# A change to a kernel

A Trainium2 kernel in raw Bass. Each change is traced through the code before it is run; then its result is given, and at the end why.

## The inputs

From the reference program:

~~~python
D_MODEL = 1024
BATCH = 1
SEQ = 256
DEPTH = 2
MEM_LEN = 256
N_EVEN = (DEPTH + 1) // 2
N_ODD = DEPTH // 2
EPS = 1e-6
NEG_INF = -1e30
A_GROUPS = 4
A_CH = 128
A_WIDTH = A_GROUPS * A_CH
A_CHUNK = 128
B_HEADS = 8
B_KV_HEADS = 2
B_Q_PER_KV = B_HEADS // B_KV_HEADS
B_HEAD_DIM = 64
B_WIDTH = B_HEADS * B_HEAD_DIM
B_KV_WIDTH = B_KV_HEADS * B_HEAD_DIM
B_HALF_WINDOW = 128
B_BLOCK = 128
EVEN_IN = 2 * A_WIDTH + B_WIDTH + 2 * B_KV_WIDTH
EVEN_OUT = A_WIDTH + B_WIDTH
C_PAIRS = ((128, 1), (512, 4), (2048, 16))
C_GROUPS = len(C_PAIRS)
C_HEADS = 8
C_HEAD_DIM = 128
C_WIDTH = C_HEADS * C_HEAD_DIM
C_BLOCK = 64
ODD_IN = C_GROUPS * 3 * C_WIDTH
REL_BUCKETS = 32
REL_MAX_DIST = 1024
REL_HEADS = 8
X_HEADS = 4
X_HEAD_DIM = 128
X_WIDTH = X_HEADS * X_HEAD_DIM
MOE_GROUPS = 4
MOE_EPG = 4
MOE_TOP_K = 2
D_EXPERT = 512
kernel_name = 'hybrid_sgu_swa_dilated_hmoe_encoder'
~~~

The reference program's inputs, by name, type and shape:

~~~text
x: float32 [1, 256, 1024]
mem: float32 [1, 256, 1024]
ln_mix: float32 [2, 1024]
ln_cross: float32 [2, 1024]
ln_mem: float32 [2, 1024]
ln_ffn: float32 [2, 1024]
ln_final: float32 [1024]
rel_table: float32 [32, 8]
even_w_in: float32 [1, 1024, 1792]
even_w_out: float32 [1, 1024, 1024]
sgu_ln_g: float32 [1, 512]
sgu_ln_b: float32 [1, 512]
sgu_w: float32 [1, 4, 128, 128]
sgu_b: float32 [1, 4, 128]
attn_sink: float32 [1, 8]
odd_w_in: float32 [1, 1024, 9216]
odd_w_out: float32 [1, 1024, 1024]
xq_w: float32 [2, 1024, 512]
xkv_w: float32 [2, 1024, 1024]
xo_w: float32 [2, 512, 1024]
router_group_w: float32 [2, 1024, 4]
router_group_b: float32 [2, 4]
router_expert_w: float32 [2, 1024, 4, 4]
router_expert_b: float32 [2, 4, 4]
expert_w_gate: float32 [2, 4, 4, 1024, 512]
expert_w_up: float32 [2, 4, 4, 1024, 512]
expert_w_down: float32 [2, 4, 4, 512, 1024]
~~~

## The kernel

This version passes the check below. Parts that the changes do not touch are left out, as marked.

~~~python
from contextlib import ExitStack
import numpy as np
import concourse.bass as bass
from concourse import mybir
F32 = mybir.dt.float32
I32 = mybir.dt.int32
ALU = mybir.AluOpType
ACT = mybir.ActivationFunctionType
AX = mybir.AxisListType
P = 128
D = 1024
SEQ = 256
MEM = 256
DEPTH = 2
TILES = SEQ // P
CH = D // P
# ... lines 17 to 25 left out
CG = len(C_PAIRS)
X_HEADS = 4
BUCKETS = 32
MAX_DIST = 1024
GROUPS = 4
EPG = 4
NR = GROUPS + GROUPS * EPG
FE = 512
FC = FE // P
EXPERTS = GROUPS * EPG
SLOTS = 64
SHARE = SLOTS // TILES
DUOS = EXPERTS // 2
# ... lines 39 to 45 stand in the diff
MAGIC = float(0x5F3759DF - 0x400000 - 0x40000000)
def bucket(rel):
    half = BUCKETS // 2
    exact = half // 2
# ... lines 50 to 52 left out
    else:
        b = min(exact + int(np.log(n / exact) / np.log(MAX_DIST / exact) * (half - exact)), half - 1)
    return b + (half if rel > 0 else 0)
def bias_selectors():
    e = np.zeros((BUCKETS + 1, 1 + CG, SPAN), np.float32)
    for i in range(SPAN):
# ... lines 59 to 61 left out
        for m, ok in enumerate(allowed):
# ... lines 63 to 77 left out
def encoder(nc, x, mem, norm_gains, ln_final, rel_table, even_w_in, even_w_out,
# ... lines 79 to 81 left out
    with ExitStack() as ctx:
        def sb(name, shape, dt=F32):
            return ctx.enter_context(nc.sbuf_tensor(name, shape, dt))
        def sem(name):
            return ctx.enter_context(nc.semaphore(name))
        ring = sb("ring", [P, RING, SLOT])
        h = sb("h", [P, TILES, D])
        nrm = sb("nrm", [P, TILES, CH, P])
        late_slot = sb("late", [P, SLOT])
# ... lines 91 to 98 left out
        gmem, gmix, gcross, gffn, gtok = (gains[:, i] for i in range(5))
# ... lines 100 to 121 left out
        scratch = sb("scratch", [P, SCRATCH])
# ... lines 123 to 126 left out
        class Area:
            def __init__(self):
                self.at = 0
            def take(self, n):
                self.at += n
                assert self.at <= SCRATCH
                return scratch[:, self.at - n:self.at]
# ... lines 134 to 136 left out
        q4 = a.take(4 * SEQ).rearrange("p (b s) -> p b s", b=4)
        prob = nrm.rearrange("p t c q -> p (t c q)").rearrange("p (n t k) -> p n t k", n=4, t=2)
        probT = a.take(4 * 2 * 256).rearrange("p (n b q) -> p n b q", n=4, b=2)
        yT = a.take(8 * SEQ).rearrange("p (j s) -> p j s", j=8)
        mT1 = a.take(CH * MEM).rearrange("p (c m) -> p c m", c=CH)
        tbias = a.take(B_HEADS * 384).rearrange("p (h x) -> p h x", h=B_HEADS)
        va = a.take(TILES * A_WIDTH).rearrange("p (t c) -> p t c", t=TILES)
        uT = a.take(A_GROUPS * SEQ).rearrange("p (g s) -> p g s", g=A_GROUPS)
        kTe = a.take(2 * SEQ).rearrange("p (n s) -> p n s", n=2)
        ve = a.take(SEQ).rearrange("p (t c) -> p t c", t=TILES)
        sguw = a.take(4 * P).rearrange("p (g q) -> p g q", g=4)
        wsT = a.take(4 * P).rearrange("p (g q) -> p g q", g=4)
        lng = a.take(A_WIDTH)
        lnb = a.take(A_WIDTH)
        sgub = a.take(4 * P).rearrange("p (g q) -> p g q", g=4)
        mem_rows = scratch[:, 0:TILES * D].rearrange("p (t d) -> p t d", t=TILES)
        rbc1 = scratch[:, TILES * D:TILES * D + SEQ]
        mT0 = two_of(tbias)[:, 0:CH * MEM].rearrange("p (c m) -> p c m", c=CH)
        vec = yT
        sel33 = va
        a = Area()
        hb = a.take(2 * CG * REACH).rearrange("p (n g x) -> p n g x", n=2, g=CG)
# ... lines 159 to 202 stand in the diff
        biasd = nc.dram_tensor("bias_rows", [(1 + CG) * B_HEADS * SPAN], F32, kind="Internal").ap()
        landed = [sem(f"weights_landed{i}") for i in range(RING)]
        ring_used = sem("ring_slots_used")
# ... lines 206 to 211 stand in the diff
        down_half = sem("left_columns_of_last_down_matrices_landed")
        mem_in = sem("mem_loaded")
        x_in = sem("x_loaded")
# ... lines 215 to 275 left out
        gate_ps = sem("gate_products_in_psum")
        silu_sb = sem("silu_in_sbuf")
        up_ps = sem("up_products_in_psum")
        hid_sb = sem("hidden_rows_ready")
        hT_ps = sem("hidden_transposed")
# ... lines 281 to 286 left out
        SECOND = ("sel", "parts", "tokens", "gate_in", "up_in", "down_in", "gate_ps", "up_ps", "silu", "hid",
                  "hT_ps", "hT_sb", "y_ps", "y_sb", "proj", "step")
        second = [{n: sem(f"second_pass{l}_{n}") for n in SECOND} for l in range(DEPTH)]
# ... lines 290 to 294 left out
        MATRICES = 3 * EXPERTS
        PRODUCTS = [("gate", 0), ("up", 0)]
        for q in range(DUOS - 2):
            PRODUCTS += [("gate", q + 1), ("down", q), ("up", q + 1)]
        PRODUCTS += [("gate", DUOS - 1), ("up", DUOS - 1), ("down", DUOS - 2), ("down", DUOS - 1)]
        PLACE = {p: 2 * n for n, p in enumerate(PRODUCTS)}
# ... lines 301 to 307 stand in the diff
        W_XO1 = W_XQ1 + 1
        W_MOE1 = W_XO1 + 1
        W_MOE = [W_MOE0, W_MOE1]
# ... lines 311 to 315 left out
        QUARTERS = 4
        PARTS.update({n + RING + i: QUARTERS for n in W_MOE for i in range(RING)})
        landed_at, level = [], [0] * RING
        for i in range(W_MOE1 + MATRICES - len(HELD)):
# ... lines 320 to 323 left out
        def ring_index(l, m):
            return None if m in HELD else W_MOE[l] + m - sum(m > n for n in HELD)
        def matrix(l, m):
            return HELD[m][0] if m in HELD else slot(ring_index(l, m))
        def matrix_in(eng, l, m):
            if m in HELD:
                eng.wait_ge(HELD[m][1], 16 * (l + 1))
# ... lines 331 to 343 left out
        def number_moe(l):
            number(f"router{l}", *["v1b"] * (l == 0), f"pos{l}", *[f"gather{l}0{j}" for j in range(4)])
            for q in range(DUOS):
                g, half = divmod(q, 2)
# ... lines 348 to 362 left out
        def pbank(name):
            return bank[6 + k_of(name) % 2]
# ... lines 365 to 368 left out
        def piece_in(eng, name, rounds=0):
            eng.wait_ge(piece_ready, k_of(name) + 1 + rounds * 2)
# ... lines 371 to 404 left out
        def _(sp):
            def load(n, dst, src, turns=0):
                if n >= RING:
                    sp.wait_ge(ring_used, n - RING + 1 + turns * RING)
                sp.dma_start(dst, src).then_inc(landed[n % RING], 16)
# ... lines 410 to 435 left out
            def experts(l):
                weights = {"gate": expert_w_gate, "up": expert_w_up, "down": expert_w_down}
                def rows_of(m):
                    kind, q = PRODUCTS[m // 2]
                    src, e = weights[kind], 2 * q + m % 2
                    return src[l, e // EPG, e % EPG].rearrange("(p c) n -> p (c n)", p=P)
                def load_expert(l, m, behind):
                    if behind in (0, 2, 4):
                        for n in range(QUARTERS):
                            if n < QUARTERS - 1:
                                sp.wait_ge(quarter_used, (QUARTERS - 1) * (3 * l + behind // 2) + n + 1)
                            else:
                                sp.wait_ge((gate_ps, up_ps, gate_ps)[behind // 2], l * DUOS + (1, 1, 2)[behind // 2])
                            cols = slice(n * SLOT // QUARTERS, (n + 1) * SLOT // QUARTERS)
                            for i in (m, m + 1):
                                k = ring_index(l, i)
                                sp.dma_start(matrix(l, i)[:, cols], rows_of(i)[:, cols]).then_inc(landed[k % RING], 16)
                    elif behind not in (1, 3, 5):
                        load(ring_index(l, m), matrix(l, m), rows_of(m))
                if l == 0:
# ... lines 456 to 464 stand in the diff
                        sp.dma_start(late_slot[:, :], rows_of(LATE)).then_inc(late_in, 16)
                    if m not in HELD:
                        load_expert(l, m, ring_index(l, m) - W_MOE[l] - RING)
                def by_half(m, n):
                    w = rows_of(m)
                    if m < MATRICES - 2:
                        cut = slice(n * SLOT // 2, (n + 1) * SLOT // 2)
                        return matrix(l, m)[:, cut], w[:, cut]
                    cut = slice(n * 512, (n + 1) * 512)
                    return (v.rearrange("p (c n) -> p c n", c=FC)[:, :, cut] for v in (matrix(l, m), w))
                for pair, first in ((MATRICES - 6, up_half), (MATRICES - 4, next_half), (MATRICES - 2, down_half)):
                    if pair == MATRICES - 2:
                        second_pass(l)
                    for n in range(2):
                        for m in (pair, pair + 1):
# ... lines 480 to 482 left out
                            dst, src = by_half(m, n)
                            sp.dma_start(dst, src).then_inc(landed[k % RING] if n else first, 16)
            def second_pass(l):
# ... lines 486 to 488 left out
                def w(src, e):
                    flat = src.rearrange("l g e d f -> (l g e d f)")
                    at = sp.snap(e * (D * FE) + l * EXPERTS * D * FE)
                    return flat[bass.ds(at, D * FE)].rearrange("(p n) -> p n", p=P)
                with sp.If(flag > 0):
                    sp.wait_ge(gate_ps, l * DUOS + DUOS // 2 + 1)
                    with sp.Fori(0, EXPERTS) as e:
                        for k in range(2):
                            sp.wait_ge(s["sel"], e * 2 + k + 1)
                            sp.dma_start(wa, w(expert_w_gate, e)).then_inc(s["gate_in"], 16)
                            sp.dma_start(wb, w(expert_w_up, e)).then_inc(s["up_in"], 16)
                            sp.wait_ge(s["gate_ps"], e * 2 + k + 1)
                            sp.dma_start(wa, w(expert_w_down, e)).then_inc(s["down_in"], 16)
                    sp.wait_ge(s["y_ps"], 2 * EXPERTS)
            cross(0)
            experts(0)
            def head_weights(hd, n, turns=0):
                w = odd_w_in[0].rearrange("(c p) (g w n) -> p c g w n", c=CH, g=CG, w=3)
                hd = worked_out(hd)
                for which in range(3):
                    if n + which >= RING:
                        sp.wait_ge(ring_used, n + which - RING + 1 + turns * RING)
                    dst = slot(n + which)[:, 0:CH * CG * P].rearrange("p (c g e) -> p c g e", c=CH, g=CG)
                    for g in range(CG):
                        sp.dma_start(dst[:, :, g, :], w[:, :, g, which, bass.ds(hd, P)]).then_inc(landed[(n + which) % RING], 16)
# ... lines 514 to 519 left out
            sp.wait_ge(up_ps, DUOS)
# ... lines 521 to 536 left out
            for i in range(4):
                t, f = divmod(i, 2)
                sp.wait_ge(fin_set, i + 1)
                sp.dma_start(out[0, t * P:(t + 1) * P, f * 512:(f + 1) * 512],
                             nrm[:, t, 4 * f:4 * f + 4].rearrange("p c q -> p (c q)")).then_inc(out_done, 16)
# ... lines 542 to 565 left out
        def evacuate_filler(eng, is_act, name):
# ... lines 567 to 574 left out
            elif name in ("v1a", "v1b"):
                t = "ab".index(name[2])
                evacuate(eng, is_act, name, xv[1][:, t, :], scale=root("m", t))
        def evacuate_norm(eng, is_act, name):
# ... lines 579 to 582 left out
            for j in range(4):
# ... lines 584 to 586 left out
                if j < 2:
                    piece_in(eng, k)
                else:
                    eng.wait_ge(norm_ps, 2 * NORM_SEQ[name] + j - 1)
                b = pbank(k) if j < 2 else bank[2 + j]
                for i in range(2):
                    c = 2 * j + i
                    for gain, dst in NORMS[name][1]:
                        src = b[:, i * SEQ:(i + 1) * SEQ]
                        if name == "1":
                            last = nc.vector.scalar_tensor_tensor(out=dst[:, c, :], in0=src, scalar=gain[:, c:c + 1],
                                                                  in1=rbc1, op0=ALU.mult, op1=ALU.mult)
                        elif name == "4" and is_act:
                            last = nc.scalar.activation(classes(dst[:, c, :]), by_class(src), ACT.Copy, scale=gain[:, c:c + 1])
                        elif name == "4":
                            last = nc.vector.tensor_scalar(classes(dst[:, c, :]), by_class(src), gain[:, c:c + 1], None, ALU.mult)
                        elif is_act:
                            last = nc.scalar.activation(dst[:, c, :], src, ACT.Copy, scale=gain[:, c:c + 1])
                        else:
                            last = nc.vector.tensor_scalar(dst[:, c, :], src, gain[:, c:c + 1], None, ALU.mult)
                last.then_inc(evac[k % 2] if j < 2 else norm_sb[j - 2], 1)
        def rows(t):
# ... lines 609 to 616 stand in the diff
        def expert_rows(half, i, t):
            to, at = SHARE * (2 * half + i), SLOTS * i + SHARE * t
            return ysb[to:to + SHARE, t, :], banks[at:at + SHARE, 3:5, :].rearrange("p b n -> p (b n)")
# ... lines 620 to 625 left out
        def evacuate(eng, is_act, name, dst, src=None, func=None, scale=None):
            if by_act(name) != is_act:
                return
            piece_in(eng, name)
            src = pbank(name)[:, :] if src is None else src
            if is_act:
                if scale is not None:
                    eng.wait_ge(rstd_set, 1)
                nc.scalar.activation(dst, src, func or ACT.Copy, scale=1.0 if scale is None else scale).then_inc(evac[PIECES[name] % 2], 1)
            elif scale is None:
                nc.vector.tensor_copy(dst, src).then_inc(evac[PIECES[name] % 2], 1)
            else:
                nc.vector.tensor_scalar(dst, src, scale, None, ALU.mult).then_inc(evac[PIECES[name] % 2], 1)
        def evacuate_keys(eng, is_act, name, dst):
            if is_act:
                return
            piece_in(eng, name)
            nc.vector.tensor_tensor(dst, pbank(name).rearrange("p (b s) -> p b s", b=2),
# ... lines 644 to 662 left out
        def odd_piece_out(eng, is_act, m, turns, par):
# ... lines 664 to 678 left out
            else:
                last = nc.scalar.activation(ov[:, par, kind - 3, :], b[:, 0:CG * P], ACT.Copy,
                                            scale=class_roots[:, kind - 3:kind - 2])
            last.then_inc(evac[k % 2], 1)
        @block.scalar
        def _(act):
# ... lines 685 to 690 left out
            def norm(name, middle=lambda: None):
# ... lines 692 to 697 left out
                if name in "47":
                    for n in range(3):
                        t, f = by_columns(n)
                        cols = slice(f * 512, (f + 1) * 512)
# ... lines 702 to 708 left out
                def rows_for_gathers(t):
                    return nc.scalar.activation(nrm[:, t].rearrange("p c q -> p q c"),
                                                src[:, t, :].rearrange("p (q c) -> p q c", c=CH), ACT.Copy,
                                                scale=root(name, t))
# ... lines 713 to 766 left out
            def experts(l):
# ... lines 768 to 772 left out
                    evacuate_filler(act, True, "v1b")
                def gathered(g, j):
                    k = PIECES[f"gather{l}{g}{j}"]
# ... lines 776 to 783 stand in the diff
                def silu_of(q):
# ... lines 785 to 792 stand in the diff
                def rows_out(q):
                    act.wait_ge(y_ps, l * DUOS + q + 1)
                    for i in range(2):
                        dst, src = expert_rows(q % 2, i, 0)
                        last = copy(dst, src)
                    last.then_inc(y_act, 1)
                silu_of(0)
                for q in range(DUOS - 1):
                    g, half = divmod(q, 2)
# ... lines 802 to 804 left out
                    if half == 0:
                        k = PIECES[f"selT{l}{g}"]
                        piece_in(act, k)
                        copy(two(scat), pbank(k)[:, 0:SEQ]).then_inc(evac[k % 2], 1)
                    if q == DUOS - 2:
                        second_pass(l, flag)
                    if half == 0 and g + 1 < GROUPS:
# ... lines 812 to 815 left out
                    if half == 0 and g + 1 < GROUPS:
# ... lines 817 to 829 left out
            def second_pass(l, flag):
                s = second[l]
                with act.If(flag > 0):
                    act.wait_ge(hid_sb, (l + 1) * DUOS - 1)
# ... lines 834 to 840 stand in the diff
            act.wait_ge(vec_ps, 1)
            for m in range(1 + CG):
                last = copy(two(vec[0:B_HEADS])[:, m * SPAN:(m + 1) * SPAN], bank[m][0:B_HEADS, :])
# ... lines 844 to 878 left out
            def o_pT_out(i, turns=0):
                for b in range(2):
                    act.wait_ge(o_pT_ps, 2 * i + b + 1 + turns * 4)
                    copy(opT[:, b, :], bank[2 + b][:, :]).then_inc(o_pT_sb, 1)
# ... lines 883 to 904 left out
        def _(pool):
# ... lines 906 to 918 left out
            for l in range(DEPTH):
# ... lines 920 to 923 left out
                pool.dma_start(rb[:, l, 0:GROUPS], router_group_b[l].partition_broadcast(P)).then_inc(router_in, 16)
# ... lines 925 to 929 left out
        def _(pe):
# ... lines 931 to 938 left out
            def mm(dst, lhsT, rhs, start, stop):
                return giving_back(nc.tensor.matmul(dst, lhsT, rhs, start=start, stop=stop))
            def flip(dst, src):
                return giving_back(nc.tensor.transpose(dst, src, ident))
# ... lines 943 to 1230 left out
            def experts(l, name):
# ... lines 1232 to 1235 left out
                for t in range(TILES):
                    for c in range(CH):
                        normed(None if t else name, c)
                        last = mm(pbank(k)[:, t * NR:(t + 1) * NR], nT[:, c, t * P:(t + 1) * P], rw[:, l, c, :],
# ... lines 1240 to 1247 left out
                b = pbank(k)
                both = mask.rearrange("p t g e -> p (t g e)")
                mm(b[:, 0:TILES * EXPERTS], earlier, both, True, True)
                mm(b[:, TILES * EXPERTS:2 * TILES * EXPERTS], ones, both, True, True).then_inc(piece_ready, 1)
                def gather(g, j):
                    k = f"gather{l}{g}{j}"
                    pe.wait_ge(nrm_set, l + 1)
                    pe.wait_ge(sel_set, GROUPS * l + g + 1)
                    piece_free(pe, k)
# ... lines 1257 to 1270 stand in the diff
                    t, f = divmod(i, 2)
                    if i == 0:
                        pe.wait_ge(y_act, of_duo(l, 2 * g + 2))
                        pe.wait_ge(y_dve, of_duo(l, 2 * g + 2))
                        piece_out(pe, f"selT{l}{g}")
                    piece_free(pe, k)
                    nc.tensor.matmul(pbank(k)[:, :], scat[:, t, :], ysb[:, t, f * 512:(f + 1) * 512], start=True,
                                     stop=True).then_inc(piece_ready, 1)
                def hidden_flips(q):
                    x = l * DUOS + q
                    pe.wait_ge(hid_sb, x + 1)
                    if x:
                        pe.wait_ge(hT_sb, x)
                    for c in range(FC):
                        last = flip(bank[2][:, c * P:(c + 1) * P], hid[:, c, :])
                    last.then_inc(hT_ps, 1)
                def products(kind, q, flipped=None):
                    m = PLACE[kind, q]
                    b, ready = {"gate": (bank[0], gate_ps), "up": (bank[1], up_ps)}[kind]
                    halved = m == PLACE["up", DUOS - 1]
                    if halved:
                        pe.wait_ge(up_half, 32 * (l + 1))
# ... lines 1293 to 1300 stand in the diff
                        if c == CH // 2:
                            if halved:
                                matrix_in(pe, l, m)
                                matrix_in(pe, l, m + 1)
# ... lines 1305 to 1311 stand in the diff
                            if m in (0, 2, 4) and i == 1 and c in (1, 3, 5):
                                last.then_inc(quarter_used, 1)
                    last.then_inc(ready, 1)
                    if m + 1 not in HELD:
                        slots_read()
                def down_part(q, f, c, to, src):
                    m = PLACE["down", q]
                    for i in range(2):
                        w = matrix(l, m + i).rearrange("p (c n) -> p c n", c=FC)
                        last = mm(bank[to[f]][SLOTS * i:SLOTS * (i + 1), :], src[:, c, SLOTS * i:SLOTS * (i + 1)],
                                  w[:, c, f * 512:(f + 1) * 512], c == 0, c == FC - 1)
                        if f == 1 and c == FC - 1 and i == 0:
                            last.then_inc(ring_used, 1)
                    return last
                def down_products(q, flipped=None):
                    m = PLACE["down", q]
# ... lines 1328 to 1337 left out
                    for c in range(FC):
                        if c == FC // 2:
# ... lines 1340 to 1364 left out
                if l:
                    pe.wait_ge(silu_sb, l * DUOS)
                products("gate", 0)
                if l:
                    pe.wait_ge(hid_sb, l * DUOS)
                products("up", 0)
                for q in range(DUOS - 1):
                    x = l * DUOS + q
                    g, half = divmod(q, 2)
# ... lines 1374 to 1389 left out
                    pe.wait_ge(silu_sb, x + 1)
# ... lines 1391 to 1394 left out
                    if q < DUOS - 2:
                        down_products(q)
                        pe.wait_ge(hid_sb, x + 1)
                        products("up", q + 1)
                    else:
                        pe.wait_ge(hid_sb, x + 1)
# ... lines 1401 to 1411 left out
            def second_pass(l, flag):
                s = second[l]
                with pe.If(flag > 0):
                    pe.wait_ge(silu_sb, (l + 1) * DUOS - 1)
                    pe.wait_ge(hid_sb, (l + 1) * DUOS - 1)
                    pe.wait_ge(hT_sb, (l + 1) * DUOS - 2)
                    with pe.Fori(0, EXPERTS) as e:
                        for k in range(2):
                            pe.wait_ge(s["sel"], e * 2 + k + 1)
# ... lines 1421 to 1428 left out
                            last.then_inc(s["gate_ps"], 1)
# ... lines 1430 to 1432 left out
                            last.then_inc(s["up_ps"], 1)
                            pe.wait_ge(s["hid"], e * 2 + k + 1)
                            for c in range(FC):
                                last = flip(bank[2][:, c * P:(c + 1) * P], hidr[:, c, :])
                            last.then_inc(s["hT_ps"], 1)
# ... lines 1438 to 1449 left out
                    pe.wait_ge(s["step"], 8 * EXPERTS)
# ... lines 1451 to 1554 left out
        def _(dve):
# ... lines 1556 to 1561 left out
            def rsqrt(rst, tiles):
                cols = [slice(t, t + 1) for t in tiles]
# ... lines 1564 to 1584 left out
            def add_rows(l, g, i):
# ... lines 1586 to 1589 left out
                v.tensor_tensor(r, pbank(k)[:, :], r, ALU.add).then_inc(evac[k % 2], 1)
            def norm(name, middle=lambda: None):
# ... lines 1592 to 1622 left out
                def spread_out(dst):
                    dve.wait_ge(rbc_ps, SPREAD[name] + 1)
                    b = spread_bank(name)[:, 0:SEQ]
                    (v.tensor_copy(classes(dst), by_class(b)) if name == "4" else v.tensor_copy(dst, b)).then_inc(rbc_sb, 1)
# ... lines 1627 to 1638 left out
                if name == "7":
# ... lines 1640 to 1643 left out
                    for t in range(TILES):
                        for f in range(2):
                            cols = slice(f * 512, (f + 1) * 512)
                            v.scalar_tensor_tensor(out=rows(t)[:, cols], in0=src[:, t, cols], scalar=rst[:, t:t + 1],
                                                   in1=lnf[:, cols], op0=ALU.mult, op1=ALU.mult).then_inc(fin_set, 1)
# ... lines 1649 to 1807 left out
            def route(l):
# ... lines 1809 to 1811 left out
                for t in range(TILES):
                    last = v.scalar_tensor_tensor(out=lg[:, t], in0=pbank(k)[:, t * NR:(t + 1) * NR],
# ... lines 1814 to 1817 left out
                places = rank.rearrange("p (t n e) -> p t n e", t=TILES, e=EPG)
                step(v.tensor_scalar(oh, places[:, :, 0, :], 0.0, None, ALU.is_equal))
                def chosen(dst, place, op):
                    for t in range(TILES):
                        last = v.scalar_tensor_tensor(out=dst[:, t], in0=places[:, t, 1:1 + GROUPS, :], scalar=place,
                                                      in1=oh[:, t].unsqueeze(2).to_broadcast([P, GROUPS, EPG]),
                                                      op0=op, op1=ALU.mult)
                    return last
                chosen(mask, 1.5, ALU.is_lt).then_inc(mask_set, 1)
                glog, elog = lg[:, :, 0:GROUPS], lg[:, :, GROUPS:NR]
                step(v.tensor_reduce(gm, glog, AX.X, ALU.max))
                v.tensor_tensor(gd, glog, per_token(gm, 4), ALU.subtract).then_inc(r_in, 1)
                chosen(first, 0.0, ALU.is_equal)
                step(chosen(runner, 1.0, ALU.is_equal))
                for best, of in ((m1, first), (m2, runner)):
                    for t in range(TILES):
                        last = v.tensor_tensor_reduce(spare[:, t].rearrange("p g e -> p (g e)"), elog[:, t],
# ... lines 1835 to 1841 left out
                k = f"pos{l}"
                piece_in(dve, k)
                step(v.scalar_tensor_tensor(out=key.rearrange("p t g e -> p t (g e)"),
# ... lines 1845 to 1852 stand in the diff
                                    ALU.is_equal).then_inc(sel_set, 1)
                selectors_of(0)
                v.tensor_reduce(most, pbank(k)[:, 32:64], AX.X, ALU.max).then_inc(evac[PIECES[k] % 2], 1)
                selectors_of(1)
                piece_out(dve, k)
                step(v.tensor_scalar(most, most, SHARE + 0.5, None, ALU.is_gt))
                v.tensor_copy(ovf[:, l:l + 1], most).then_inc(ovf_set, 1)
# ... lines 1860 to 1867 left out
                for t in range(TILES):
                    last = v.tensor_scalar(gates[:, t], first[:, t], w1[:, t:t + 1], None, ALU.mult)
                step(last)
                for t in range(TILES):
                    last = v.scalar_tensor_tensor(out=gates[:, t], in0=runner[:, t], scalar=w2[:, t:t + 1], in1=gates[:, t],
                                                  op0=ALU.mult, op1=ALU.add)
                step(last)
                for j in (0, 2):
                    k = PIECES[f"gather{l}0{j}"]
# ... lines 1877 to 1893 stand in the diff
                    x = l * DUOS + q
                    dve.wait_ge(up_ps, x + 1)
                    dve.wait_ge(silu_sb, x + 1)
# ... lines 1897 to 1903 stand in the diff
                    if q == DUOS // 2:
                        dve.wait_ge(ovf_set, l + 1)
# ... lines 1906 to 1911 stand in the diff
                    if q == DUOS - 2:
                        second_pass(l, flag)
                        hidden(q + 1)
# ... lines 1915 to 1917 left out
                    for i in range(2):
                        dst, src = expert_rows(half, i, 1)
                        last = v.tensor_scalar(dst, src, 1.0, None, ALU.mult)
                    last.then_inc(y_dve, 1)
                    if half == 0 and g + 1 < GROUPS:
# ... lines 1923 to 1931 left out
            def second_pass(l, flag):
                s = second[l]
                with dve.If(flag > 0):
                    piece_in(dve, f"selT{l}{GROUPS - 1}")
                    with dve.Fori(0, EXPERTS) as e:
                        for k in range(2):
                            v.tensor_scalar(kcur, key.rearrange("p t g e -> p t (g e)")[:, :, bass.ds(e, 1)].rearrange("p t o -> p (t o)"), 1.0, None, ALU.mult)
                            v.tensor_scalar(gcur, gates.rearrange("p t g e -> p t (g e)")[:, :, bass.ds(e, 1)].rearrange("p t o -> p (t o)"), 1.0, None, ALU.mult).then_inc(s["step"], 1)
                            dve.wait_ge(s["step"], e * 8 + 4 * k + 1)
                            v.tensor_scalar(selr, slotno, float(SHARE), kcur[:, k:k + 1], ALU.add, ALU.is_equal).then_inc(s["step"], 1)
                            dve.wait_ge(s["step"], e * 8 + 4 * k + 2)
                            v.tensor_scalar(gselr, selr, gcur[:, k:k + 1], None, ALU.mult).then_inc(s["sel"], 1)
                            dve.wait_ge(s["parts"], e * 2 + k + 1)
                            v.tensor_copy(scatr, bank[0][:, 0:P])
                            for c in range(CH):
                                last = v.tensor_scalar(xrest[:, c, :], bank[2 + c // 4][:, (c % 4) * P:(c % 4 + 1) * P],
                                                       gtok[:, l, c:c + 1], None, ALU.mult)
                            last.then_inc(s["tokens"], 1)
# ... lines 1950 to 1956 stand in the diff
                            last.then_inc(s["y_sb"], 1)
                            dve.wait_ge(s["proj"], e * 2 + k + 1)
                            for f in range(2):
# ... lines 1960 to 2014 left out
          "router_group_w", "router_group_b", "router_expert_w", "router_expert_b",
          "expert_w_gate", "expert_w_up", "expert_w_down"]
# ... lines 2017 to 2023 stand in the diff
    for name in INPUTS + list(shaped):
        a = np.ascontiguousarray(inputs[name] if name in inputs else shaped[name])
        arrays[name + "_in"] = a
        args.append(nc.dram_tensor(name + "_in", a.shape, mybir.dt.from_np(a.dtype), kind="ExternalInput").ap())
    out = nc.dram_tensor("out", (1, SEQ, D), F32, kind="ExternalOutput").ap()
# ... lines 2029 to 2031 left out
~~~

## The check

Each version is built for the chip and then run in the instruction-level simulator with its race detector on. The run must end, and the outputs must be finite and agree with the reference within bounds. A version can fail by a data race, a semaphore race, a deadlock, NaN or inf, wrong values, a read of memory that it has not written, or a refusal by the build. The simulator fills memory that was never written with NaN and refuses most reads of bytes that still belong to an earlier tile. The race detector takes semaphore waits and drains, with what follows from them, as order. Queue order serves between TensorE's matmuls and transposes, except in the row-tile case below; on another engine it does not order a compute instruction's write after an earlier compute instruction's read, whatever the distance. It also counts as data races, when nothing orders them, two engines on one PSUM bank and 32-partition quadrant, reads included; two matmuls from different row tiles of one tiling mode into one bank and quadrant; and two Pool instructions in which different Q7 cores both read or both write the same 16 partitions, the cores being counted from each operand's start partition. A wait on an engine's compute instruction covers its earlier compute instructions. Most reads of SBUF or PSUM bytes last written under another tensor's name are refused, padding included.

## Change 1, to the kernel above

~~~diff
--- before.py
+++ after.py
@@ -39,7 +39,7 @@
 RING = 6
 SLOT = 4096
 SPAN = 512
-SCRATCH = 18176
+SCRATCH = 19808
 REACH = 260
 CLASSES = 4
 NORM_COUNT = 8
@@ -159,44 +159,49 @@
         oq = a.take(CG * SEQ).rearrange("p (g s) -> p g s", g=CG)
         ok = a.take(CG * SEQ).rearrange("p (g s) -> p g s", g=CG)
         ov = a.take(2 * TILES * CG * P).rearrange("p (n t c) -> p n t c", n=2, t=TILES)
-        op = a.take(2 * 512).rearrange("p (t k) -> p t k", t=2)
-        opT = a.take(2 * 512).rearrange("p (b q) -> p b q", b=2)
+        op, opT = (nrm[:, n].rearrange("p c q -> p (c q)").rearrange("p (t k) -> p t k", t=2) for n in range(2))
         oyT = a.take(C_HEADS * SEQ).rearrange("p (j s) -> p j s", j=C_HEADS)
         a = Area()
-        xg = a.take(2 * CH * EPG * SLOTS).rearrange("p (n c s) -> p n c s", n=2, c=CH)
+        xg = a.take(3 * CH * 2 * SLOTS).rearrange("p (c n s) -> p c n s", c=CH, n=3)
         ysb = a.take(TILES * D).rearrange("p (t d) -> p t d", t=TILES)
         xrest = ysb[:, 0].rearrange("p (c s) -> p c s", c=CH)
         yrest = ysb[:, 1]
-        sel = a.take(TILES * EXPERTS * SHARE).rearrange("p (t s) -> p t s", t=TILES)
-        silu = a.take(FE)
+        sel = a.take(TILES * 2 * P).rearrange("p (n t s) -> p n t s", n=2, t=TILES)
         hid = a.take(FE).rearrange("p (c f) -> p c f", c=FC)
+        silu = hid
         hidT, last_hidT = (a.take(FE).rearrange("p (c s) -> p c s", c=FC) for _ in range(2))
         scat = a.take(TILES * P).rearrange("p (t q) -> p t q", t=TILES)
-        selr, gselr, scatr = (sel[:, 0, n * P:(n + 1) * P] for n in range(3))
+        selr, gselr, scatr = sel[:, 0, 0], sel[:, 0, 1], sel[:, 1, 0]
+        hidr, silur = (xg[:, FC * n:FC * (n + 1), 2, :] for n in range(2))
         kcur = a.take(TILES)
         gcur = a.take(TILES)
-        lg = a.take(TILES * NR).rearrange("p (t n) -> p t n", t=TILES)
+        key, gates = (a.take(TILES * EXPERTS).rearrange("p (t g e) -> p t g e", t=TILES, g=GROUPS) for _ in range(2))
+        assert a.at <= SCRATCH - 3 * SLOT
+        fourth_slot, third_slot, spare_slot = (scratch[:, SCRATCH - n * SLOT:SCRATCH - (n - 1) * SLOT] for n in (3, 2, 1))
+        wa, wb = late_slot[:, :], spare_slot
+        spent = last_hidT.rearrange("p c s -> p (c s)")
+        taken = [0]
+        def passing(n):
+            taken[0] += n
+            assert taken[0] <= FE
+            return spent[:, taken[0] - n:taken[0]]
         def small(*dims):
             n = TILES
             for d in dims:
                 n *= d
-            v = a.take(n)
+            v = passing(n)
             if dims == ():
                 return v
             if len(dims) == 1:
                 return v.rearrange("p (t n) -> p t n", t=TILES)
             return v.rearrange("p (t g e) -> p t g e", t=TILES, g=dims[0])
+        lg = small(NR)
         gm, gsum, ggate, m1, m2, behind, ex2, w1, w2 = (small() for _ in range(9))
         gd, eg, oh = (small(4) for _ in range(3))
-        first, runner, spare, mask, key, gates = (small(4, 4) for _ in range(6))
-        above = a.take(TILES * 5 * 12)
-        rank = a.take(TILES * 5 * 4)
-        most = a.take(1)
-        hidr = sel[:, 1].rearrange("p (c f) -> p c f", c=FC)
-        assert a.at <= SCRATCH - 2 * SLOT
-        third_slot = scratch[:, SCRATCH - 2 * SLOT:SCRATCH - SLOT]
-        spare_slot = scratch[:, SCRATCH - SLOT:SCRATCH]
-        wa, wb = late_slot[:, :], spare_slot
+        first, runner, spare, mask = (small(4, 4) for _ in range(4))
+        above = passing(TILES * 5 * 12)
+        rank = passing(TILES * 5 * 4)
+        most = passing(1)
         lnf = xkT[1].rearrange("p j m -> p (j m)")
         banks = ctx.enter_context(nc.psum_tensor("banks", [P, 8, 512], F32))
         bank = [banks[:, i, :] for i in range(8)]
@@ -206,6 +211,7 @@
         spare_in = sem("spare_slot_landed")
         late_in = sem("late_slot_landed")
         third_in = sem("third_slot_landed")
+        fourth_in = sem("fourth_slot_landed")
         quarter_used = sem("quarters_of_first_duo_used")
         up_half = sem("first_chunks_of_last_up_matrices_landed")
         next_half = sem("first_chunks_of_next_to_last_down_matrices_landed")
@@ -301,7 +307,9 @@
         SPARE = PLACE["gate", DUOS // 2]
         LATE = SPARE + 1
         THIRD = PLACE["gate", DUOS // 2 + 1]
-        HELD = {SPARE: (spare_slot, spare_in), LATE: (late_slot, late_in), THIRD: (third_slot, third_in)}
+        FOURTH = PLACE["up", DUOS // 2 + 1]
+        HELD = {SPARE: (spare_slot, spare_in), LATE: (late_slot, late_in), THIRD: (third_slot, third_in),
+                FOURTH: (fourth_slot, fourth_in)}
         W_ODD = W_MOE0 + MATRICES - len(HELD)
         W_OO = W_ODD + 3 * C_HEADS
         W_XQ1 = W_OO + 2
@@ -456,9 +464,10 @@
                     sp.wait_ge(ya_set, 2)
                     sp.wait_ge(e_pv_ps, PAIRS)
                 else:
-                    sp.wait_ge(gate_ps, DUOS // 2 + 2)
+                    sp.wait_ge(up_ps, DUOS // 2 + 2)
                 sp.dma_start(spare_slot, rows_of(SPARE)).then_inc(spare_in, 16)
                 sp.dma_start(third_slot, rows_of(THIRD)).then_inc(third_in, 16)
+                sp.dma_start(fourth_slot, rows_of(FOURTH)).then_inc(fourth_in, 16)
                 for m in range(MATRICES - 6):
                     if m == RING:
                         piece_in(sp, f"router{l}")
@@ -609,8 +618,13 @@
             return nrm[:, t].rearrange("p c q -> p (c q)")
         def tiles(cols):
             return cols.rearrange("p (t e s) -> p t e s", t=TILES, e=EPG)
-        def by_tile(cols):
-            return cols.rearrange("p (e t s) -> p t e s", t=TILES, e=EPG)
+        def gathered_rows(g, c, src):
+            halves = [(2 * g + n) % 3 for n in range(2)]
+            if halves[0] < halves[1]:
+                runs = [(xg[:, c, halves[0]:halves[1] + 1, :].rearrange("p n s -> p (n s)"), tiles(src))]
+            else:
+                runs = [(xg[:, c, n, :], tiles(src)[:, :, 2 * i:2 * i + 2]) for i, n in enumerate(halves)]
+            return [(to.rearrange("p (e t s) -> p t e s", t=TILES, s=SHARE), rows) for to, rows in runs]
         def expert_columns(i, t, f):
             to, at, cols = SHARE * (2 + i), SLOTS * i + SHARE * t, slice(f * 512, (f + 1) * 512)
             return ysb[to:to + SHARE, t, cols], bank[LAST_DOWN[f]][at:at + SHARE, :]
@@ -776,8 +790,8 @@
                     piece_in(act, k)
                     for i in range(2):
                         c = 2 * j + i
-                        last = nc.scalar.activation(by_tile(xg[:, g % 2, c, :]), tiles(pbank(k)[:, i * 256:(i + 1) * 256]),
-                                                    ACT.Copy, scale=gtok[:, l, c:c + 1])
+                        for dst, src in gathered_rows(g, c, pbank(k)[:, i * 256:(i + 1) * 256]):
+                            last = nc.scalar.activation(dst, src, ACT.Copy, scale=gtok[:, l, c:c + 1])
                     last.then_inc(evac[k % 2], 1)
                 gathered(0, 1)
                 gathered(0, 3)
@@ -785,8 +799,9 @@
                     x = l * DUOS + q
                     act.wait_ge(gate_ps, x + 1)
                     if x:
-                        act.wait_ge(hid_sb, x)
-                    nc.scalar.activation(silu, bank[0][:, :], ACT.Silu).then_inc(silu_sb, 1)
+                        act.wait_ge(hT_ps, x)
+                    nc.scalar.activation(silu.rearrange("p c f -> p f c"), bank[0].rearrange("p (f c) -> p f c", c=FC),
+                                         ACT.Silu).then_inc(silu_sb, 1)
                 def hidden_turned(q):
                     act.wait_ge(hT_ps, l * DUOS + q + 1)
                     copy(two(last_hidT if q == DUOS - 1 else hidT), bank[2][:, :]).then_inc(hT_sb, 1)
@@ -834,7 +849,8 @@
                     with act.Fori(0, EXPERTS) as e:
                         for k in range(2):
                             act.wait_ge(s["gate_ps"], e * 2 + k + 1)
-                            nc.scalar.activation(silu, bank[0][:, :], ACT.Silu).then_inc(s["silu"], 1)
+                            nc.scalar.activation(silur.rearrange("p c f -> p f c"),
+                                                 bank[0].rearrange("p (f c) -> p f c", c=FC), ACT.Silu).then_inc(s["silu"], 1)
                             act.wait_ge(s["hT_ps"], e * 2 + k + 1)
                             copy(two(last_hidT), bank[2][:, :]).then_inc(s["hT_sb"], 1)
             norm("m")
@@ -1257,14 +1273,14 @@
                     for i in range(2):
                         for t in range(TILES):
                             at = i * SEQ + t * P
-                            last = mm(pbank(k)[:, at:at + P], nrm[:, t, 2 * j + i, :], sel[:, t, P * g:P * (g + 1)], True, True)
+                            last = mm(pbank(k)[:, at:at + P], nrm[:, t, 2 * j + i, :], sel[:, g % 2, t], True, True)
                     last.then_inc(piece_ready, 1)
                 def turned_selectors(g):
                     k = f"selT{l}{g}"
                     pe.wait_ge(gated_set, GROUPS * l + g + 1)
                     piece_free(pe, k)
                     for t in range(TILES):
-                        last = flip(pbank(k)[:, t * P:(t + 1) * P], sel[:, t, g * P:(g + 1) * P])
+                        last = flip(pbank(k)[:, t * P:(t + 1) * P], sel[:, g % 2, t])
                     last.then_inc(piece_ready, 1)
                 def scatter(g, i):
                     k = f"scatter{l}{g}{i}"
@@ -1293,8 +1309,7 @@
                     else:
                         matrix_in(pe, l, m)
                         matrix_in(pe, l, m + 1)
-                    x = xg[:, (q // 2) % 2]
-                    at = P * (q % 2)
+                    x = xg[:, :, q % 3]
                     for c in range(CH):
                         if m == 0 and c % 2 == 0:
                             piece_out(pe, f"gather{l}0{c // 2}")
@@ -1305,7 +1320,7 @@
                             if flipped is not None:
                                 hidden_flips(flipped)
                         for i in range(2):
-                            last = mm(b[SLOTS * i:SLOTS * (i + 1), :], x[:, c, at + SLOTS * i:at + SLOTS * (i + 1)],
+                            last = mm(b[SLOTS * i:SLOTS * (i + 1), :], x[:, c, SLOTS * i:SLOTS * (i + 1)],
                                       matrix(l, m + i).rearrange("p (c n) -> p c n", c=CH)[:, c, :], c == 0, c == CH - 1)
                             if c == CH - 1 and i == 0 and m not in HELD:
                                 last.then_inc(ring_used, 1)
@@ -1845,8 +1860,10 @@
                                             in0=pbank(k)[:, 0:32].rearrange("p (t n) -> p t n", t=TILES), scalar=1.0,
                                             in1=mask.rearrange("p t g e -> p t (g e)"), op0=ALU.add, op1=ALU.mult))
                 def of_group(g):
-                    return sel[:, :, P * g:P * (g + 1)].rearrange("p t (e s) -> p t e s", e=EPG)
+                    return sel[:, g % 2].rearrange("p t (e s) -> p t e s", e=EPG)
                 def selectors_of(g):
+                    if g >= 2:
+                        piece_in(dve, f"selT{l}{g - 2}")
                     v.tensor_tensor(of_group(g),
                                     slotno[:, 0:SHARE].unsqueeze(1).unsqueeze(1).to_broadcast([P, TILES, EPG, SHARE]),
                                     key[:, :, g].unsqueeze(3).to_broadcast([P, TILES, EPG, SHARE]),
@@ -1877,17 +1894,16 @@
                     piece_in(dve, k)
                     for i in range(2):
                         c = 2 * j + i
-                        last = v.tensor_scalar(by_tile(xg[:, 0, c, :]), tiles(pbank(k)[:, i * 256:(i + 1) * 256]),
-                                               gtok[:, l, c:c + 1], None, ALU.mult)
+                        for dst, src in gathered_rows(0, c, pbank(k)[:, i * 256:(i + 1) * 256]):
+                            last = v.tensor_scalar(dst, src, gtok[:, l, c:c + 1], None, ALU.mult)
                     last.then_inc(evac[k % 2], 1)
-                selectors_of(2)
-                selectors_of(3)
+                return selectors_of
             def experts(l):
-                route(l)
+                selectors_of = route(l)
                 def gate_selectors(g):
                     piece_in(dve, f"gather{l}{g}3")
                     dve.wait_ge(sel_set, GROUPS * l + g + 1)
-                    cols = sel[:, :, P * g:P * (g + 1)].rearrange("p t (e s) -> p t e s", e=EPG)
+                    cols = sel[:, g % 2].rearrange("p t (e s) -> p t e s", e=EPG)
                     v.tensor_tensor(cols, cols, gates[:, :, g].unsqueeze(3).to_broadcast([P, TILES, EPG, SHARE]),
                                     ALU.mult).then_inc(gated_set, 1)
                 def hidden(q):
@@ -1897,7 +1913,7 @@
                     if x:
                         dve.wait_ge(hT_ps, x)
                     v.tensor_tensor(hid.rearrange("p c f -> p f c"), bank[1].rearrange("p (f c) -> p f c", c=FC),
-                                    silu.rearrange("p (f c) -> p f c", c=FC), ALU.mult).then_inc(hid_sb, 1)
+                                    silu.rearrange("p c f -> p f c"), ALU.mult).then_inc(hid_sb, 1)
                 gate_selectors(0)
                 for q in range(DUOS):
                     g, half = divmod(q, 2)
@@ -1906,6 +1922,8 @@
                         flag = dve.value_load(ovf[0:1, l:l + 1], min_val=0, max_val=1)
                     if q < DUOS - 1:
                         hidden(q)
+                    if half and g + 2 < GROUPS:
+                        selectors_of(g + 2)
                     if closes_group(q):
                         for i in range(4):
                             add_rows(l, g - 1, i)
@@ -1950,7 +1968,7 @@
                             dve.wait_ge(s["up_ps"], e * 2 + k + 1)
                             dve.wait_ge(s["silu"], e * 2 + k + 1)
                             v.tensor_tensor(hidr.rearrange("p c f -> p f c"), bank[1].rearrange("p (f c) -> p f c", c=FC),
-                                            silu.rearrange("p (f c) -> p f c", c=FC), ALU.mult).then_inc(s["hid"], 1)
+                                            silur.rearrange("p c f -> p f c"), ALU.mult).then_inc(s["hid"], 1)
                             dve.wait_ge(s["y_ps"], e * 2 + k + 1)
                             for f in range(2):
                                 last = v.tensor_copy(yrest[:, f * 512:(f + 1) * 512], bank[3 + f][:, :])
@@ -2017,7 +2035,7 @@
 def kernel(**inputs):
     import concourse.bacc as bacc
     from concourse.bass_utils import run_bass_kernel_spmd
-    nc = bacc.Bacc("TRN2", target_bir_lowering=False, num_devices=1, dynamic_dma_scratch_size=8192)
+    nc = bacc.Bacc("TRN2", target_bir_lowering=False, num_devices=1, dynamic_dma_scratch_size=4096)
     arrays, args = {}, []
     inputs = dict(inputs, norm_gains=laid_out_gains(*(inputs[n] for n in ("ln_mem", "ln_mix", "ln_cross", "ln_ffn"))))
     shaped = {"consts": constants(), "selectors": bias_selectors().reshape(BUCKETS + 1, -1)}
~~~

### Trace

1. Hunks in order.
 - SCRATCH rises by 1632 floats.
 - `op, opT` move into `nrm`. `xg` becomes three half-groups, `sel` two groups, and `silu` aliases `hid`. `hidr`/`silur` sit in `xg` half 2.
 - `key, gates` get their own space. A fourth held slot appears. `lg`, `gm` … `rank`, `most` move into `spent`, which is `last_hidT`.
 - Semaphore `fourth_in`; `HELD` gains `FOURTH`; the SP wait becomes `up_ps` and a third load is added.
 - `gathered_rows` replaces `by_tile`, on ACT and DVE.
 - ACT `silu_of` waits `hT_ps`, and its layout changes in both passes.
 - PE `gather`, `turned_selectors` and `products` take new indices.
 - DVE `selectors_of` waits for `selT`; groups 2 and 3 are made inside the duo loop; `hidden` multiplies in place.
 - DMA scratch goes from 8192 to 4096.

2. Space. Expert area: `xg` 3·8·2·64 = 3072, `ysb` to 5120, `sel` to 5632, `hid` to 6144, `hidT` to 6656, `last_hidT` to 7168, `scat` to 7424, `kcur`/`gcur` to 7428, `key`/`gates` to 7492. The limit is 19808 − 12288 = 7520, so the assert holds. `passing` takes 40+18+24+128+120+40+1 = 371 ≤ 512. SBUF grows by 6528 bytes per partition and the DMA scratch shrinks; the whole total cannot be formed because the other tensors are left out.

3. Does `xg` still have correct widths? 3072/(8·3) = 128 columns per half, so `x[:, c, SLOTS*i:SLOTS*(i+1)]` fits. `hidr` is `xg[:, 0:4, 2, :]`, 4×128. In `gathered_rows`, g=0 gives halves [0,1], one run of 256; g=1 gives [2,0], two runs of two experts; g=2 gives [1,2]; g=3 gives [0,1]. Duo q reads half q%3: q=2→2, q=3→0, q=4→1, q=5→2, q=6→0, q=7→1. The indices agree.

4. Is a half overwritten while read? Group 1 writes halves 2 and 0, and half 0 is duo 0's. `products("gate", 0)` and `products("up", 0)` are issued before the duo loop, ahead of group 1's gathers. The Trainium skill's TensorE page states that MATMULs complete in program order, so ACT's wait on a gather piece covers them. Group 2 writes halves 1 and 2; `up` of duo 2 is issued in trip q=1, before the group 2 gathers if those sit in trip q=2, as group-ahead gathering on `half == 0` suggests. The exact gather lines are left out.

5. Does in-place silu deadlock or race? `silu_of(q)` waits `act.wait_ge(hT_ps, x)`: flips of duo q−1 have read `hid`. DVE waits `silu_sb` x+1 and writes each element where it read it, same access pattern. Flips wait `hid_sb` x+1. `products` issues `hidden_flips(flipped)` at its middle, before its closing increment, so the awaited flips do not depend on the next silu. Closed.

6. Do the rotating selectors hold? For g=2 DVE runs `selectors_of(2)` after `hidden(1)`, waiting for `selT{l}0`. ACT consumes `selT0` in trip q=0, so its flip is issued early; it also comes after gather 0, so both readers of slot 0 are past. `gated_set` of group 1 stays in slot 1. Group 3 follows in trip q=3. No cycle shows in the printed lines.

7. Fourth slot. `FOURTH` is `PLACE["up", 5]`, even, and its partner m+1 is not held, so `if m + 1 not in HELD` behaves as for `THIRD`. Ring numbers come from `HELD`. At l=1 the wait `up_ps` ≥ 6 covers duo 5's up product of layer 0. At l=0 the slot covers floats 7520–11616: most of `tbias`, `va`, part of `uT`. The waits `ya_set` 2 and `e_pv_ps` PAIRS stand before the load, and the earlier third slot (9984–14080) already needed them for the tail of `tbias`, `va` and `uT`; `tbias` feeds scores that precede those products. Closed on what is printed.

8. `op`/`opT` in `nrm`: `nrm[:, n]` is 1024 floats, rearranged to 2×512, legal. The layer 0 gathers that read `nrm` precede the odd mixer. The norm lines that also use `nrm` are partly left out.

9. Who else owns 6656–7168, the new home of the routing temporaries? In the even area: `q4` 0–1024, `probT` to 3072, `yT` to 5120, `mT1` 5120–7168 (if lines 134 to 136 take nothing). So `last_hidT` lies on chunks 6 and 7 of `mT1`. Is `mT1` still live during layer 0's routing? The numbering is `f"router{l}", *["v1b"] * (l == 0), f"pos{l}"`: the filler `v1b` stands between router and positions. It evacuates to `xv[1][:, t, :]` with t=1 and `root("m", t)`, i.e. layer 1's memory values for rows 128–255. That product needs the layer 1 memory chunks, which are `mT1`: columns 128–255 of chunk 6 are floats 6784–6912.

10. Which temporaries fall there? `lg` 6656–6696, the nine smalls to 6714, `gd, eg, oh` to 6738, `first` to 6770, `runner` to 6802, `spare` to 6834, `mask` to 6866, `above` to 6986, `rank` to 7026. So part of `runner`, all of `spare` and `mask`, and the start of `above` lie on bytes that `v1b` reads. A shift from the left-out lines would move `mT1`, but the 371 temporaries exceed one 256-column chunk, so a moderate shift still meets such columns.

11. Is there an order? DVE's `route` begins from the router piece: it writes `lg` from `pbank(k)`, then the rank temporaries, and `chosen(mask, 1.5, ALU.is_lt).then_inc(mask_set, 1)`. PE's position product reads `mask`, so these writes come before `pos0` can exist, while `v1b` is numbered after the router. A wait on the router piece covers PE work up to the router, not the later `v1b`. The first printed DVE wait that would cover `v1b` is `piece_in(dve, k)` for `pos{l}`, after the `mask` write. The head of `route` (1809–1811) is left out, but the hunk adds no wait there.

12. Did the former layout avoid it? `sel` was at 6144–7168 and `ysb` reached 6144, both on `mT1`, but `sel` is written only after `pos`, and `ysb` later still. `lg` and the rest began at 9476, on `tbias`, dead by then. So nothing needed a further wait against `v1b` before the change.

13. Weighing. The first fault met is DVE writing the routing temporaries in layer 0 over `mT1` while TensorE's `v1b` may still read it: a write after read across engines with no printed wait between. Overwritten values would also be wrong, but the detector reports the unordered pair. Remaining doubt lies in the left-out head of `route` and the `v1b` operand line. A data race is expected.

Verdict before the run: it fails with a data race (chance of passing: 15 in 100).

### Result

The version failed with a data race.

~~~text
RaceCondition: Single-core race (core 0)
WRITE(scratch) without proper synchronization with prior op READ(scratch) which is PE instruction #475, but this WRITE is only synchronized with PE instructions through #468.
Prior Instruction I-1890 :  PE Matmult out=[dt.float32@banks_set+3072:[[4096, 128], [1, 512]]] in=[dt.float32@ring_set+23552:[[24576, 128], [1, 512]], dt.float32@scratch_set+6784:[[19808, 128], [1, 128]]] start_tensor_calc=False stop_tensor_calc=False tile_size=(128, 128) tile_position=(0, 0) 
Current Instruction I-4649 : DVE TensorTensor wait:S[bank7_evacuated]>=14 out=[dt.float32@scratch_set+6869:[[19808, 128], [4, 30]]] in=[dt.float32@scratch_set+6656:[[19808, 128], [4, 10], [1, 3]], dt.float32@scratch_set+6657:[[19808, 128], [4, 10], [1, 3]]] op=AluOpType.is_ge 
~~~

## Trying a fix

Steps 9 to 11 found this. The TensorE read at float 6784 is chunk 6 of `mT1`, rows 128–255, feeding bank 6 for `v1b`; the DVE write at 6869 is in `above`. TensorE #475 exceeds #468, so `route` needs the `v1b` piece in layer 0.

~~~diff
--- before.py
+++ after.py
@@ -1825,4 +1825,6 @@
                 dve.wait_ge(router_in, ROUTER)
                 piece_in(dve, k)
+                if l == 0:
+                    piece_in(dve, "v1b")
                 for t in range(TILES):
                     last = v.scalar_tensor_tensor(out=lg[:, t], in0=pbank(k)[:, t * NR:(t + 1) * NR],
~~~

`v1b` is numbered before `pos0`, so its piece puts the `mT1` reads before every temporary. A deadlock is the new risk: `v1b` must not wait for the router's evacuation or `mask_set`. It fills bank 6 while the router appears to use bank 7, and a `mask_set` wait before `v1b` would have ordered the reported pair. Unseen owners of the fourth slot and of `nrm`, and the smaller DMA scratch, may still hide a fault. Chance of passing: 80 in 100.

The patched version passed the check.

The run confirms that a layer 0 wait for `v1b` orders the reads before the reported write, with no deadlock; the patched version was not run on a chip. It cures the fault and keeps the whole change. It gives up the overlap of `v1b` with the `lg` writes, which stay in columns 0–127 of the chunk, so a wait after that loop would also serve. The smaller DMA scratch was not tested alone.

## Why change 1 failed

The rule, from the message and the check: a write after another engine's read needs a semaphore wait to order it. In the original kernel `lg` and the rest began at 9476, outside `mT1`, so no order against `v1b` was needed.

A chip is exposed too: the Trainium skill's architecture overview calls unsynced concurrent access to one memory a real hazard, and `v1b` could multiply routing numbers.

The trace in hindsight. The forecast before the first run was right. Step 9 decided it by placing `last_hidT` on chunks 6 and 7 of `mT1` and naming the address that the message prints; steps 10 and 11 gave the extent of `above` and the missing order.

Step 9 assumed that lines 134 to 136 take nothing, and the printed addresses fit that. Step 11 left the head of `route` open, and the message settles that it held no covering wait. Steps 4 and 8 rested partly on left-out gather and norm lines; the patched version's pass found no fault there under the check. Step 13's wrong values are a consequence that no run showed.

To carry over. When scratch temporaries move onto another buffer's columns, check them against every overlay of the same scratch at the time of their first write, including filler matmuls issued between the last awaited product and the next wait.
